# A change to a kernel

A Trainium2 kernel in raw Bass. Each change is traced through the code before it is run; then its result is given, and at the end why.

## The inputs

From the reference program:

~~~python
D_MODEL = 1024
BATCH = 1
SEQ = 512
DEPTH = 1
DEC_BATCH = 8
DEC_SEQ = 1
PAST_LEN = 2048
PAGE_SIZE = 128
HEAD_DIM = 64
MIX_WIDTH = D_MODEL
A_WIDTH = MIX_WIDTH // 2
A_GROUPS = A_WIDTH // HEAD_DIM
CHUNK = 128
B_WIDTH = MIX_WIDTH - A_WIDTH
B_HEADS = B_WIDTH // HEAD_DIM
KV_HEADS = 2
Q_PER_KV = B_HEADS // KV_HEADS
KV_WIDTH = KV_HEADS * HEAD_DIM
WINDOW = 128
IN_WIDTH = 2 * A_WIDTH + B_WIDTH + 2 * KV_WIDTH
N_EXPERTS = 32
TOP_K = 4
D_FF = D_MODEL
SWIGLU_ALPHA = 1.702
SWIGLU_LIMIT = 7.0
PLE_DIM = 256
MOE_BLOCK = 128
EPS = 1e-5
kernel_name = 'hymba_gmlp_swa_sink_moe_ple_step'
_drawn_inputs = setup_inputs
def setup_inputs(seed: int = 0) -> dict:
    key = jax.random.key(seed)
    ks = iter(jax.random.split(key, 32))
    def nrm(shape, scale):
        return scale * jax.random.normal(next(ks), shape, jnp.float32)
    L = DEPTH
    w = min(WINDOW, PAST_LEN)
    return {
        'x_prompt': nrm((BATCH, SEQ, D_MODEL), 1.0),
        'x_sample': nrm((DEC_BATCH, DEC_SEQ, D_MODEL), 1.0),
        'cache_swa_k': nrm((L, DEC_BATCH, w, KV_HEADS, HEAD_DIM), 1.0),
        'cache_swa_v': nrm((L, DEC_BATCH, w, KV_HEADS, HEAD_DIM), 1.0),
        'p_prompt': nrm((L, BATCH, SEQ, PLE_DIM), 1.0),
        'p_sample': nrm((L, DEC_BATCH, DEC_SEQ, PLE_DIM), 1.0),
        'g_mix': 1.0 + nrm((L, D_MODEL), 0.05),
        'w_in': nrm((L, D_MODEL, IN_WIDTH), D_MODEL ** -0.5),
        'ln_v_g': 1.0 + nrm((L, A_WIDTH), 0.05),
        'ln_v_b': nrm((L, A_WIDTH), 0.02),
        'w_sp': nrm((L, A_GROUPS, CHUNK, CHUNK), CHUNK ** -0.5),
        'b_sp': 1.0 + nrm((L, A_GROUPS, CHUNK), 0.05),
        'sinks': nrm((L, B_HEADS), 0.5),
        'g_out_a': 1.0 + nrm((L, A_WIDTH), 0.05),
        'g_out_b': 1.0 + nrm((L, B_WIDTH), 0.05),
        'w_o': nrm((L, MIX_WIDTH, D_MODEL), MIX_WIDTH ** -0.5),
        'g_moe': 1.0 + nrm((L, D_MODEL), 0.05),
        'w_router': nrm((L, D_MODEL, N_EXPERTS), D_MODEL ** -0.5),
        'b_router': nrm((L, N_EXPERTS), 0.01),
        'w_gu': nrm((L, N_EXPERTS, D_MODEL, 2 * D_FF), D_MODEL ** -0.5),
        'b_gu': nrm((L, N_EXPERTS, 2 * D_FF), 0.02),
        'w_dn': nrm((L, N_EXPERTS, D_FF, D_MODEL), D_FF ** -0.5),
        'b_dn': nrm((L, N_EXPERTS, D_MODEL), 0.02),
        'g_ple': 1.0 + nrm((L, D_MODEL), 0.05),
        'w_ple_gate': nrm((L, D_MODEL, D_MODEL), D_MODEL ** -0.5),
        'w_ple_proj': nrm((L, PLE_DIM, D_MODEL), PLE_DIM ** -0.5),
        'g_final': 1.0 + nrm((D_MODEL,), 0.05),
    }
def setup_inputs(seed=0):
    import zlib
    import numpy as np
    out = dict(_drawn_inputs(seed))
    spreads = {}
    factors = {'ln_v_b': 2.88, 'b_gu': 6.982, 'b_dn': 8.0, 'g_ple': 8.0}
    for name, (base, spread) in spreads.items():
        noise = np.random.default_rng([zlib.crc32(name.encode()), seed]).standard_normal(out[name].shape)
        drawn = base * np.exp(spread * noise) if base else spread * noise
        out[name] = __import__('jax').numpy.asarray(drawn.astype(out[name].dtype))
    for name, factor in factors.items():
        out[name] = (out[name] * factor).astype(out[name].dtype)
    return out
~~~

## The kernel

This version passes the check below. Parts that the changes do not touch are left out, as marked.

~~~python
import math
from contextlib import ExitStack
import concourse.bass as bass
from concourse import mybir
F32 = mybir.dt.float32
F32R = mybir.dt.float32r
I32 = mybir.dt.int32
U32 = mybir.dt.uint32
ALU = mybir.AluOpType
ACT = mybir.ActivationFunctionType
AX = mybir.AxisListType.X
P = 128
# ... lines 13 to 20 left out
        self.count, self.grows, self.turn, self.last = {}, {}, 0, None
    def __call__(self, instruction, sem=None):
        sem = self.step if sem is None else sem
        instruction.then_inc(sem, 1)
        self.count[sem] = self.count.get(sem, 0) + 1
        self.last = sem
        return instruction
    def on(self, engine):
        self.engine = engine
        return self
    def settle(self):
        sem = self.last
        self.engine.wait_ge(sem, self.turn * self.grows.get(sem, 0) + self.count[sem])
    def enter_loop(self, turn, grows):
        self.turn, self.grows, self.entry = turn, grows, dict(self.count)
    def leave_loop(self, turns):
        for sem, n in self.count.items():
            assert n - self.entry.get(sem, 0) == self.grows.get(sem, 0), (sem, n - self.entry.get(sem, 0))
        self.count = dict(self.entry)
        self.turn = turns
# ... lines 41 to 46 left out
def hybrid_layer(nc, x_prompt, x_sample, cache_k, cache_v, p_prompt, p_sample, g_mix, w_in, ln_v_g,
# ... lines 48 to 50 left out
    SEQ, D = x_prompt.shape[1:]
    NS = x_sample.shape[0]
    NT = SEQ // P
    TILES = NT + 1
    ROWS = [P] * NT + [NS]
    TOK = SEQ + NS
    KC = D // P
    HALFK = KC // 2
    G, CH = w_sp.shape[1:3]
    HD = cache_k.shape[-1]
    KV = cache_k.shape[3]
    AW = G * HD
    H = sinks.shape[1]
    HG = H // KV
    BW = H * HD
    KVW = KV * HD
    E = w_router.shape[2]
    TOPK = 4
    PLE = w_ple_proj.shape[1]
    PC = PLE // P
    CB = 512
    OVER = TOPK * TOK // (P + 1)
    NBMAX = E + OVER
    TABLE = (NBMAX + 2) * P
    NOWHERE = 1 << 20
    assert CH == P and AW == CB and BW == CB and D == 2 * CB and KC == 8 and TOK * TOPK < NOWHERE
    SLOPES = [2.0 ** (-8.0 * (h + 1) / H) for h in range(H)]
    LEAD = 3
    TILE_B = KC * CB * 4
    HALF_B = TILE_B // 2
    RAW = -(-nc.sbuf_base // 64) * 64
    SPLIT = RAW + 6 * TILE_B
    MAIN = SPLIT + 2 * LEAD * HALF_B
    SIDE = RAW + 4 * TILE_B
    XT_B = KC * TOK * 4
    def at(name, shape, dt, offset):
        return nc.alloc_sbuf_tensor_at(name, shape, dt, offset=offset)
# ... lines 88 to 90 left out
    uq = at("uq", [P, TILES, 2 * CB], F32, MAIN + 2 * XT_B)
    va = at("va", [P, TILES, CB], F32, MAIN + 2 * XT_B + TILES * 2 * CB * 4)
    keep = MAIN + 2 * XT_B + TILES * 3 * CB * 4
    ident = at("ident", [P, P], F32, keep)
    gates = at("gates", [P, TILES, TOPK], F32, keep + 512)
    gate_table = at("gate_table", [P, TILES, E], F32, keep + 640)
# ... lines 97 to 99 left out
    def sem(name):
        return ctx.enter_context(nc.semaphore(name))
    def dram(name, shape, dt):
        return nc.dram_tensor(name, shape, dt, kind="Internal").ap()
    hn_rows = dram("hn_rows", [TOK, D], F32)
# ... lines 105 to 107 left out
    bias_rows = dram("bias_rows", [2, 4, E, CB], F32)
    bank = ctx.enter_context(nc.psum_tensor("bank", [P, 8, 512], F32))
# ... lines 110 to 119 left out
    w_dn_v = w_dn[0].rearrange("e (c p) n -> e p c n", p=P)
# ... lines 121 to 132 left out
    v_nat = at("v_nat", [P, TILES, KVW], F32, SIDE + 24576 + TILES * KVW * 4)
# ... lines 134 to 139 left out
    sink_b = at("sink_b", [P, H], F32, small + 704)
# ... lines 141 to 145 left out
    dist_f = at("dist_f", [P, 2 * P], F32, SIDE + 13312)
    alibi = at("alibi", [P, H, 2 * P], F32, SIDE)
    xT_hi = at("xT_hi", [P, KC, TOK], F32R, MAIN)
    xT_lo = at("xT_lo", [P, KC, TOK], F32R, MAIN + XT_B)
    NQ = 4
# ... lines 151 to 165 left out
    pool_steps, act_steps, dve_steps = (Signals(None, sem(n)) for n in ("pool_step", "act_step", "dve_step"))
    PAIRS = 4
    LOOP = SPLIT + 2 * PAIRS * HALF_B
    w_slot = [at(f"w_slot_{s}", [P, 2 * D], F32, RAW + s * HALF_B) for s in range(12)]
    pair_hi = [at(f"pair_hi_{s}", [P, 2 * D], F32R, SPLIT + 2 * s * HALF_B) for s in range(PAIRS)]
    pair_lo = [at(f"pair_lo_{s}", [P, 2 * D], F32R, SPLIT + (2 * s + 1) * HALF_B) for s in range(PAIRS)]
    w_landed = [sem(f"w_landed_{s}") for s in range(8)] + x_landed[0:4]
# ... lines 173 to 208 left out
    o_hi, o_lo, mix_done, y_ss, y_normed = (sem(n) for n in ("o_hi", "o_lo", "mix_done", "y_ss", "y_normed"))
# ... lines 210 to 230 left out
    def scratch(name, shape, dt=F32):
        nonlocal o
        size = 4
        for n in shape[1:]:
            size *= n
        t = at(name, shape, dt, o)
        o += -(-size // 32) * 32
        return t
    kT = scratch("kT", [P, SEQ])
    qT = scratch("qT", [P, NT, HG, P])
# ... lines 241 to 252 left out
    ysT = scratch("ysT", [P, HG, NS])
# ... lines 254 to 260 stand in the diff
    wspT_banked, wspT_ready, gate_done, gate_read = sem("wspT_banked"), sem("wspT_ready"), sem("gate_done"), sem("gate_read")
    kT_banked, kT_ready, qT_banked, qT_ready, ksT_banked, ksT_ready = (sem("kT_banked"), sem("kT_ready"),
        sem("qT_banked"), sem("qT_ready"), sem("ksT_banked"), sem("ksT_ready"))
    score_done, score_read, max_ready, exp_ready = sem("score_done"), sem("score_read"), sem("max_ready"), sem("exp_ready")
    pT_ready, pv_done, pv_read = sem("pT_ready"), sem("pv_done"), sem("pv_read")
# ... lines 266 to 273 left out
        R, st = ROWS[t], stat[0:ROWS[t], 8 * t:8 * t + 8]
        mine.settle()
        mine(nc.scalar.activation(y_junk[0:R, :], uq[0:R, t, j * CB:(j + 1) * CB], ACT.Square, accum_out=st[:, j:j + 1]))
    def y_root(t):
        st = stat[0:ROWS[t], 8 * t:8 * t + 8]
        nc.scalar.activation(st[:, 0:2], st[:, 0:2], ACT.Sqrt, scale=1.0 / CB, bias=EPS).then_inc(y_ss, 1)
    def y_norm(dve, mine, t):
        R, st = ROWS[t], stat[0:ROWS[t], 8 * t:8 * t + 8]
# ... lines 282 to 284 left out
        for j in range(2):
            part = uq[0:R, t, j * CB:(j + 1) * CB]
# ... lines 287 to 294 stand in the diff
    def s_score_bank(g):
        return bank[:, 1 + 6 * g, 0:NS * HG]
# ... lines 297 to 302 left out
    iota_e = scratch("iota_e", [P, E])
    iota_128e = scratch("iota_128e", [P, E])
    iota_i = scratch("iota_i", [P, E], I32)
    before = scratch("before", [P, P])
    ones = scratch("ones", [P, P])
    h_stat = scratch("h_stat", [P, 8 * TILES])
    gsum = scratch("gsum", [P, 2 * TILES])
    total = scratch("total", [P, E])
    extra = [scratch(f"extra_{i}", [P, E]) for i in range(3)]
    token_place = scratch("token_place", [P, TILES, TOPK, 2], I32)
    slot_i = scratch("slot_i", [P, TILES, TOPK], I32)
    slot_f = scratch("slot_f", [P, TILES, TOPK])
    beyond_i = scratch("beyond_i", [P, TILES, TOPK], I32)
# ... lines 316 to 320 left out
    onehot = scratch("onehot", [P, TILES, TOPK, E])
    chosen = scratch("chosen", [P, TILES, E])
# ... lines 323 to 328 stand in the diff
    top_f = scratch("top_f", [P, TILES, TOPK])
    beyond = scratch("beyond", [P, TILES, E])
    assert o <= small
    hn = [at(f"hn_{i}", [P, D], F32, MAIN + 2 * XT_B + TILES * 2 * CB * 4 + i * D * 4) for i in range(2)]
    NB2 = OVER + 2
    product_prod = at("product_prod", [P, TILES * TOPK, E], F32, SIDE + 8192)
    owner = at("owner", [1, NB2, E], F32, SIDE + 12288)
    owner_f = at("owner_f", [1, NB2], F32, SIDE + 12288 + NB2 * E * 4)
    iota_b = at("iota_b", [1, NB2], F32, SIDE + 12288 + NB2 * E * 4 + 128)
    LATE = MAIN + 2 * XT_B + TILES * 2 * CB * 4 + 2 * D * 4 + 512
    block_expert = at("block_expert", [1, NBMAX + 2], I32, LATE)
# ... lines 340 to 346 stand in the diff
    hn_stored, h_stored = [sem(f"hn_stored_{i}") for i in range(2)], sem("h_stored")
    route_consts, gate_in, gate_exp, chosen_ready, count_done, slots_ready, slots_stored = (sem(n) for n in (
        "route_consts", "gate_in", "gate_exp", "chosen_ready", "count_done", "slots_ready", "slots_stored"))
    placed, place_read, extra_known, beyond_ready = sem("placed"), sem("place_read"), sem("extra_known"), sem("beyond_ready")
# ... lines 351 to 357 left out
        R = ROWS[t]
# ... lines 359 to 365 left out
    def choose(dve, mine, t):
        R = ROWS[t]
# ... lines 368 to 381 left out
        if 0 < t < NT:
            mine.settle()
            mine(nc.vector.tensor_tensor(chosen_sum[:, t, :], chosen_sum[:, t - 1, :] if t > 1 else chosen[:, 0, :],
                                         chosen[:, t, :], ALU.add), chosen_ready)
    def place(dve, mine, t):
# ... lines 387 to 394 stand in the diff
                                     ALU.mult))
# ... lines 396 to 404 left out
    xg = scratch("xg", [P, D])
# ... lines 406 to 413 left out
    bias_sb = scratch("bias_sb", [P, 2 * D], F32R)
    ones_r = scratch("ones_r", [P, P], F32R)
    idx_in = scratch("idx_in", [P, 2], I32)
# ... lines 417 to 419 left out
    hi_ready, lo_ready, half_used = sem("hi_ready"), sem("lo_ready"), sem("half_used")
    xg_clear, ones_ready, xg_landed, bias_landed, idx_in_landed, idx_out_landed, y_stored = (sem(n) for n in (
        "xg_clear", "ones_ready", "xg_landed", "bias_landed", "idx_in_landed", "idx_out_landed", "y_stored"))
    xg_turned, xg_hi_ready, xg_lo_ready = sem("xg_turned"), sem("xg_hi_ready"), sem("xg_lo_ready")
    acts_turned, aT_hi_ready, aT_lo_ready = sem("acts_turned"), sem("aT_hi_ready"), sem("aT_lo_ready")
    gate_ready, up_read, acts_ready, y_ready = sem("gate_ready"), sem("up_read"), sem("acts_ready"), sem("y_ready")
    def piece(b, k):
        return k if isinstance(b, int) and b == 0 else 12 * b - 4 + k
# ... lines 428 to 484 left out
    with nc.Block() as block:
        @block.sync
        def _(sp):
# ... lines 488 to 526 left out
            for t in range(TILES):
                sp.wait_ge(h_ready, 2 * t + 2)
                sp.dma_start(rows_of(h_rows, t), uq[0:ROWS[t], t, :]).then_inc(h_stored, 16)
                if t == 0:
                    sp.dma_start(x_res[NT], x_s).then_inc(x_res_landed[0], 16)
                if t == NT:
# ... lines 533 to 542 stand in the diff
                    sp.wait_ge(hi_ready, piece(b - 1, c) + 1)
                    sp.wait_ge(lo_ready, piece(b - 1, c) + 1)
                    sp.dma_start(w_slot[c][:], gate_up_rows(e, c)).then_inc(w_landed[c], 16)
            def down(b):
                e = expert_of(sp, b)
                for j in range(4):
                    sp.wait_ge(hi_ready, piece(b, 8 + j) + 1)
                    sp.wait_ge(lo_ready, piece(b, 8 + j) + 1)
                    sp.dma_start(w_slot[8 + j][:], down_rows(e, j)).then_inc(w_landed[8 + j], 16)
            sp.wait_ge(extra_known, 1)
# ... lines 553 to 558 stand in the diff
            sp.wait_ge(half_used, piece(nb - 1, 0) + 1)
# ... lines 560 to 562 left out
            for w in range(2):
                sp.wait_ge(hi_ready, piece(nb - 1, 2 * w + 1) + 1)
                sp.wait_ge(lo_ready, piece(nb - 1, 2 * w + 1) + 1)
                sp.dma_start(raw[w][:], w_pg_v[:, :, w * CB:(w + 1) * CB]).then_inc(raw_landed[w], 16)
            sp.wait_ge(hi_ready, piece(nb - 1, 5) + 1)
# ... lines 568 to 590 left out
        def _(pool):
# ... lines 592 to 608 left out
            pool.dma_start(sink_b[:], sinks[0:1, :].to_broadcast([P, H])).then_inc(consts_landed, 16)
            pool.wait_ge(consts_landed, 16 * (7 + NS))
            nc.gpsimd.affine_select(out=wsp[:], in_=wsp[:], compare_op=ALU.is_ge, fill=0.0, base=0,
                                    pattern=[[0, G], [-1, P]], channel_multiplier=1).then_inc(wsp_cut, 1)
# ... lines 613 to 615 left out
            mine(nc.gpsimd.tensor_copy(dist_f[:], dist_i[:]))
# ... lines 617 to 623 stand in the diff
            mine.settle()
            nc.gpsimd.affine_select(out=alibi[:], in_=alibi[:], compare_op=ALU.is_ge, fill=NEG, base=-1,
                                    pattern=[[0, H], [1, 2 * P]], channel_multiplier=-1).then_inc(alibi_ready, 1)
# ... lines 627 to 630 left out
            nc.gpsimd.iota(dist_s[:, 0:1].bitcast(I32), pattern=[[0, 1]], base=P - 1, channel_multiplier=-1).then_inc(iota_ready, 1)
# ... lines 632 to 636 left out
            pool.wait_ge(score_read, len(UNITS))
# ... lines 638 to 641 left out
            mine.settle()
# ... lines 643 to 656 stand in the diff
                pool.wait_ge(beyond_ready, 1)
                for t in range(TILES):
                    scatter(t, beyond_i)
                pool.wait_ge(slots_stored, 2 * 16 * TILES * TOPK)
# ... lines 661 to 682 stand in the diff
                pool.dma_start(idx_out[:], slot_table[bass.ds(b * P, P), :] if not isinstance(b, int)
# ... lines 684 to 686 left out
                pool.sem_inc(indices_seen, 1)
# ... lines 688 to 698 stand in the diff
            fetch(2)
            bias(2)
# ... lines 701 to 709 left out
        def _(act):
# ... lines 711 to 755 left out
            def q_turned(n):
                act.wait_ge(qT_banked, n + 1)
                nc.scalar.activation(qT[:, n, :, :], bank[:, 4 + n, :], ACT.Copy).then_inc(qT_ready, 1)
            def wsp_turned(j):
                act.wait_ge(wspT_banked, j + 1)
# ... lines 761 to 767 stand in the diff
                for i in range(HG):
                    nc.scalar.activation(pr[:, i, lo:2 * P], pr[:, i, lo:2 * P], ACT.Exp, bias=st[:, 1, i:i + 1],
# ... lines 770 to 776 stand in the diff
                else:
                    nc.scalar.activation(pT[:], bank[:, 6:8, :], ACT.Copy).then_inc(pT_ready, 1)
            def s_keys_turned(j):
                act.wait_ge(ksT_banked, j + 1)
                nc.scalar.activation(ksT[:, 4 * j:4 * j + 4, :], S_SLOT, ACT.Copy).then_inc(ksT_ready, 1)
# ... lines 782 to 909 left out
            def hi(b, k, down=0):
                act.wait_ge(w_landed[k + down], landed(b, k + down))
                if not isinstance(b, int) or piece(b, k) >= PAIRS:
                    act.wait_ge(half_used, piece(b, k) - PAIRS + 1)
                nc.scalar.activation(pair_hi[pair(b, k)][:], w_slot[k + down][:], ACT.Copy).then_inc(hi_ready, 1)
            def x_hi(b):
                act.wait_ge(xg_turned, b + 1)
                for j in range(2):
                    last = nc.scalar.activation(xg_hi[:, 4 * j:4 * j + 4, :], bank[:, 6 + j, :], ACT.Copy)
                last.then_inc(xg_hi_ready, 1)
# ... lines 920 to 936 left out
            def turn(b, down):
                if down:
                    a_hi(b - 1)
                for k in range(PAIRS, 8):
                    hi(b, k)
                if down:
                    for k in range(8, 11):
                        hi(b, k)
                gate(b)
                if down:
                    hi(b, 11)
                x_hi(b + 1)
            def ahead(b):
                for k in range(PAIRS):
# ... lines 951 to 962 stand in the diff
            with act.Fori(2, nb - 1) as b:
# ... lines 964 to 1066 left out
        def _(dve):
# ... lines 1068 to 1098 left out
            mine.settle()
            mine(nc.vector.tensor_scalar(bias_s[:], slope_s[:], dist_s[:, 1:2], None, ALU.mult))
# ... lines 1101 to 1125 stand in the diff
                mine.settle()
                mine(nc.vector.reciprocal(st[:, 5, :], st[:, 4, :]))
# ... lines 1128 to 1135 stand in the diff
                mine(nc.vector.bn_stats(bnst[0:R, t, :], va[0:R, t, :]))
# ... lines 1137 to 1261 left out
            dve.wait_ge(route_consts, 1)
# ... lines 1263 to 1268 stand in the diff
            for t in range(1, TILES):
# ... lines 1270 to 1280 left out
            mine.settle()
# ... lines 1282 to 1288 stand in the diff
                mine.settle()
                mine(nc.vector.scalar_tensor_tensor(extra[0][:], total[:], float(j * P), extra[0][:], ALU.is_gt, ALU.add))
            mine.settle()
            mine(nc.vector.tensor_tensor_scan(extra[1][:], ones[:, 0:E], extra[0][:], 0.0, ALU.mult, ALU.add))
# ... lines 1293 to 1325 stand in the diff
            def lo(b, k, down=0):
                dve.wait_ge(hi_ready, piece(b, k) + 1)
                mine(nc.vector.tensor_tensor(pair_lo[pair(b, k)][:], w_slot[k + down][:],
                                             pair_hi[pair(b, k)][:].bitcast(F32), ALU.subtract), lo_ready)
            def x_lo(b):
                dve.wait_ge(xg_hi_ready, b + 1)
                for j in range(2):
                    last = nc.vector.tensor_tensor(xg_lo[:, 4 * j:4 * j + 4, :], bank[:, 6 + j, :],
                                                   xg_hi[:, 4 * j:4 * j + 4, :].bitcast(F32), ALU.subtract)
                mine(last, xg_lo_ready)
# ... lines 1336 to 1341 left out
            def clamp(b):
                dve.wait_ge(half_used, piece(b, 7) + 1)
                for p in range(2):
                    mine(nc.vector.tensor_scalar(up_sb[:, p * CB:(p + 1) * CB], bank[:, 2 + p, :], 1.0 - LIMIT, 1.0 + LIMIT,
                                                 ALU.max, ALU.min), up_read)
            def activate(b):
                if not isinstance(b, int) or b >= 1:
                    dve.wait_ge(acts_turned, b)
                for p in range(2):
                    dve.wait_ge(gate_ready, 2 * b + p + 1)
                    dve.wait_ge(up_read, 2 * b + p + 1)
                    cols = slice(p * CB, (p + 1) * CB)
                    mine(nc.vector.scalar_tensor_tensor(acts[:, cols], gate_sb[:, cols], GATE_MAX, up_sb[:, cols],
                                                        ALU.min, ALU.mult), acts_ready)
            def turn(b, down):
                if down:
                    a_lo(b - 1)
                for k in range(PAIRS, 8):
                    lo(b, k)
                if down:
                    for k in range(8, 11):
                        lo(b, k)
                clamp(b)
                activate(b)
                if down:
                    lo(b, 11)
                x_lo(b + 1)
# ... lines 1369 to 1372 left out
            dve.wait_ge(hn_stored[1], 32)
# ... lines 1374 to 1398 stand in the diff
                ahead(b)
                turn(b, True)
# ... lines 1401 to 1503 left out
        def _(pe):
# ... lines 1505 to 1541 left out
            def turn_wsp(j):
# ... lines 1543 to 1546 left out
                for g in range(4 * j, 4 * j + 4):
# ... lines 1548 to 1554 stand in the diff
                    pe.wait_ge(kT_ready, 1)
# ... lines 1556 to 1568 stand in the diff
                else:
                    pe.wait_ge(qT_ready, NT)
                js = (1,) if n == 0 else (0, 1)
                for i in range(HG):
                    for jj, j in enumerate(js):
                        x = i * len(js) + jj
                        last = nc.tensor.transpose(bank[:, 6 + x // 4, (x % 4) * P:(x % 4 + 1) * P],
# ... lines 1576 to 1582 stand in the diff
                else:
                    pe.wait_ge(pv_read, u)
                js = (1,) if n == 0 else (0, 1)
# ... lines 1586 to 1592 stand in the diff
                if j == 0:
# ... lines 1594 to 1763 left out
            def positions(t):
                R, here = ROWS[t], chosen[0:ROWS[t], t, :]
                earlier = chosen[:, 0, :] if t <= 1 else chosen_sum[:, t - 1, :]
                if t == 0:
                    pe.wait_ge(route_consts, 1)
                else:
                    pe.wait_ge(place_read, t)
# ... lines 1771 to 1773 left out
                nc.tensor.matmul(bank[0:R, 7, 0:E], before[0:R, 0:R], here, start=t == 0, stop=True).then_inc(placed, 1)
# ... lines 1775 to 1780 stand in the diff
            mixed(0, 1)
# ... lines 1782 to 1796 left out
            positions(NT - 1)
# ... lines 1798 to 1803 stand in the diff
                pe.wait_ge(xg_landed, 16 * (b + 1))
                if not isinstance(b, int) or b >= 2:
# ... lines 1806 to 1810 left out
                last.then_inc(xg_turned, 1)
# ... lines 1812 to 1820 left out
            def gate_up(b):
                if not isinstance(b, int) or b >= 1:
                    pe.wait_ge(gate_ready, 2 * b)
# ... lines 1824 to 1830 stand in the diff
                    w_hi, w_lo = pair_hi[pair(b, c)], pair_lo[pair(b, c)]
                    pe.wait_ge(hi_ready, piece(b, c) + 1)
# ... lines 1833 to 1835 left out
                    pe.wait_ge(lo_ready, piece(b, c) + 1)
# ... lines 1837 to 1977 left out
def kernel(**inputs):
# ... lines 1979 to 1988 left out
    L, B, S, D = inputs['p_prompt'].shape[0], *inputs['x_prompt'].shape
    _, DB, W, KV, HD = inputs['cache_swa_k'].shape
# ... lines 1991 to 1999 left out
~~~

## The check

Each version is built for the chip and then run in the instruction-level simulator with its race detector on. The run must end, and the outputs must be finite and agree with the reference within bounds. A version can fail by a data race, a semaphore race, a deadlock, NaN or inf, wrong values, a read of memory that it has not written, or a refusal by the build. The simulator fills memory that was never written with NaN and refuses most reads of bytes that still belong to an earlier tile. The race detector takes semaphore waits and drains, with what follows from them, as order. Queue order serves between TensorE's matmuls and transposes, except in the row-tile case below; on another engine it does not order a compute instruction's write after an earlier compute instruction's read, whatever the distance. It also counts as data races, when nothing orders them, two engines on one PSUM bank and 32-partition quadrant, reads included; two matmuls from different row tiles of one tiling mode into one bank and quadrant; and two Pool instructions in which different Q7 cores both read or both write the same 16 partitions, the cores being counted from each operand's start partition. A wait on an engine's compute instruction covers its earlier compute instructions. Most reads of SBUF or PSUM bytes last written under another tensor's name are refused, padding included.

## Change 1, to the kernel above

~~~diff
--- before.py
+++ after.py
@@ -254,7 +254,8 @@
     k_win = scratch("k_win", [P, NS, KVW])
     assert o <= SIDE, o - SIDE
     v_win = at("v_win", [P, NS, KVW], F32, SIDE + 8192)
-    UNITS = [(n, g) for n in range(NT) for g in range(KV)]
+    HP = HG // KV
+    UNITS = [(n, p) for n in range(NT) for p in range(HG // HP)]
     LASTU = len(UNITS) - 1
     iota_ready, alibi_ready = sem("iota_ready"), sem("alibi_ready")
     win_landed, a_out = sem("win_landed"), sem("a_out")
@@ -287,8 +288,11 @@
             ins = nc.vector.scalar_tensor_tensor(part, part, st[:, 2 + j:3 + j], gain_o[0:R, j * CB:(j + 1) * CB],
                                                  ALU.mult, ALU.mult)
             mine(ins, y_normed if j == 1 else None)
+    def head_place(h):
+        g, i = divmod(h, HG)
+        return i // HP * HG + g * HP + i % HP
     def score_banks(u):
-        return bank[:, 4:6, :].rearrange("p b (i s) -> p (b i) s", s=2 * P)
+        return bank[:, 4:6, :].rearrange("p g (i s) -> p g i s", s=2 * P)
     def o_bank(u):
         return bank[:, 0, (u % 2) * HG * HD:(u % 2 + 1) * HG * HD].rearrange("p (i d) -> p i d", i=HG)
     S_SLOT = bank[:, 1, :]
@@ -323,6 +327,11 @@
     slot_e = scratch("slot_e", [P, TILES, E])
     chosen_sum = scratch("chosen_sum", [P, NT, E])
     logits = scratch("logits", [P, TILES, E])
+    in_first = scratch("in_first", [P, TILES, P])
+    iota_p = at("iota_p", [P, P], F32, SIDE + 16384)
+    iota_pi = at("iota_pi", [P, P], I32, SIDE + 16384 + 512)
+    token_from = at("token_from", [P, TILES], F32, SIDE + 16384 + 1024)
+    token_i = at("token_i", [P, TILES], I32, SIDE + 16384 + 1088)
     to_place = scratch("to_place", [P, TOPK, E])
     top = scratch("top", [P, TILES, 8])
     top_i = scratch("top_i", [P, TILES, 8], U32)
@@ -340,7 +349,7 @@
     n_extra = at("n_extra", [1, 1], I32, LATE + 256)
     any_extra = at("any_extra", [1, 1], I32, LATE + 288)
     x_res_landed, router_landed = [sem(f"x_res_landed_{t}") for t in range(NT)], sem("router_landed")
-    ys_ready, routed, scattered = sem("ys_ready"), sem("routed"), sem("scattered")
+    ys_ready, routed, scattered, bias_clear = sem("ys_ready"), sem("routed"), sem("scattered"), sem("bias_clear")
     yT_banked, yT_hi, yT_lo, h_ready = sem("yT_banked"), sem("yT_hi"), sem("yT_lo"), sem("h_ready")
     h_ss, hn_ready, hnT_banked, hnT_ready, logit_done, logit_read = (sem("h_ss"), sem("hn_ready"), sem("hnT_banked"),
         sem("hnT_ready"), sem("logit_done"), sem("logit_read"))
@@ -387,8 +396,13 @@
         R = ROWS[t]
         dve.wait_ge(placed, t + 1)
         mine(nc.vector.tensor_scalar(beyond[0:R, t, :], bank[0:R, 7, 0:E], float(P), float(NOWHERE), ALU.is_ge, ALU.mult))
-        mine(nc.vector.tensor_tensor(slot_e[0:R, t, :], bank[0:R, 7, 0:E], iota_128e[0:R, :], ALU.add), place_read)
+        mine(nc.vector.tensor_tensor(slot_e[0:R, t, :], bank[0:R, 7, 0:E], iota_128e[0:R, :], ALU.add))
         mine.settle()
+        mine(nc.vector.tensor_scalar(in_first[0:R, t, :], iota_p[0:R, :], slot_e[0:R, t, 0:1], chosen[0:R, t, 0:1],
+                                     ALU.is_equal, ALU.mult), place_read)
+        if t == NT:
+            dve.wait_ge(count_done, 2)
+            mine(nc.vector.tensor_scalar(idx_in[:, 0:1], bank[:, 0, 0:1], float(NOWHERE), None, ALU.add), xg_clear)
         mine(nc.vector.tensor_tensor(logits[0:R, t, :], slot_e[0:R, t, :], beyond[0:R, t, :], ALU.add))
         mine.settle()
         mine(nc.vector.tensor_tensor(to_place[0:R], onehot[0:R, t], logits[0:R, t, :].unsqueeze(1).to_broadcast([R, TOPK, E]),
@@ -533,10 +547,6 @@
                     expert0(range(4, 8))
                 sp.wait_ge(hn_ready, t + 1)
                 sp.dma_start(rows_of(hn_rows, t), hn[t % 2][0:ROWS[t], :]).then_inc(hn_stored[t % 2], 16)
-            sp.wait_ge(routed, 1)
-            sp.wait_ge(scattered, 1)
-            for j in range(4):
-                sp.dma_start(w_slot[8 + j][:], w_dn_v[0, :, 2 * j:2 * j + 2, :]).then_inc(w_landed[8 + j], 16)
             def gate_up(b):
                 e = expert_of(sp, b)
                 for c in range(8):
@@ -553,6 +563,10 @@
             nb = blocks(sp)
             sp.wait_ge(xg_landed, 16)
             gate_up(1)
+            sp.wait_ge(routed, 2)
+            sp.wait_ge(scattered, 1)
+            for j in range(4):
+                sp.dma_start(w_slot[8 + j][:], w_dn_v[0, :, 2 * j:2 * j + 2, :]).then_inc(w_landed[8 + j], 16)
             with sp.Fori(2, nb) as b:
                 gate_up(b)
                 down(b - 1)
@@ -617,7 +631,7 @@
             mine.settle()
             pool.wait_ge(x_ss, TILES)
             for h in range(H):
-                mine(nc.gpsimd.tensor_scalar(alibi[:, h, :], dist_f[:], -SLOPES[h], None, ALU.mult))
+                mine(nc.gpsimd.tensor_scalar(alibi[:, head_place(h), :], dist_f[:], -SLOPES[h], None, ALU.mult))
             mine.settle()
             mine(nc.gpsimd.affine_select(out=alibi[:], in_=alibi[:], compare_op=ALU.is_ge, fill=NEG, base=P,
                                          pattern=[[0, H], [-1, 2 * P]], channel_multiplier=1))
@@ -643,14 +657,29 @@
             nc.gpsimd.memset(ones[:], 1.0)
             nc.gpsimd.affine_select(out=before[:], in_=before[:], compare_op=ALU.is_ge, fill=0.0, base=-1,
                                     pattern=[[1, P]], channel_multiplier=-1).then_inc(route_consts, 1)
+            pool.wait_ge(y_normed, TILES)
+            mine(nc.gpsimd.iota(iota_pi[:], pattern=[[1, P]], base=0, channel_multiplier=0))
+            nc.gpsimd.iota(token_i[:], pattern=[[P, TILES]], base=-NOWHERE, channel_multiplier=1).then_inc(route_consts, 1)
             def scatter(t, slots):
                 for k in range(TOPK):
                     pool.indirect_dma_start(slot_table, bass.IndirectOffsetOnAxis(slots[0:ROWS[t], t, k:k + 1], 0),
                                             token_place[0:ROWS[t], t, k, :], None, bounds_check=TABLE - 1,
                                             oob_is_err=False).then_inc(slots_stored, 16)
-            for t in range(TILES):
+            for t in range(NT):
                 pool.wait_ge(slots_ready, t + 1)
                 scatter(t, slot_i)
+            last_token, last_row = pool.to_reg(TOK - 1), pool.to_reg(TOPK * TOK - 1)
+            pool.wait_ge(xg_clear, 1)
+            for i in range(2):
+                pool.wait_ge(hn_stored[i], 16 * len(range(i, TILES, 2)))
+            pool.wait_ge(xg_clear, 2)
+            pool.indirect_dma_start(xg[:], None, hn_rows, bass.IndirectOffsetOnAxis(idx_in[:, 0:1], 0),
+                                    bounds_check=last_token, oob_is_err=False).then_inc(xg_landed, 16)
+            pool.wait_ge(slots_ready, TILES)
+            scatter(NT, slot_i)
+            pool.wait_ge(bias_clear, 1)
+            pool.dma_start(bias_sb[0:2, :].rearrange("s (q n) -> s q n", q=NQ).bitcast(F32),
+                           bias_rows[:, :, 0, :]).then_inc(bias_landed, 16)
             pool.wait_ge(extra_known, 1)
             some = pool.value_load(any_extra[0:1, 0:1], min_val=0, max_val=1)
             with pool.If(some > 0):
@@ -661,22 +690,18 @@
             pool.wait_ge(slots_stored, 16 * TILES * TOPK)
             pool.sem_inc(scattered, 1)
             nb = blocks(pool)
-            last_token, last_row = pool.to_reg(TOK - 1), pool.to_reg(TOPK * TOK - 1)
             def fetch(b):
                 pool.dma_start(idx_in[:], slot_table[b * P:(b + 1) * P, :] if isinstance(b, int)
                                else slot_table[bass.ds(b * P, P), :]).then_inc(idx_in_landed, 16)
-                pool.wait_ge(idx_in_landed, 16 * (b + 1))
-                if not isinstance(b, int) or b >= 1:
-                    pool.wait_ge(xg_turned, b)
+                pool.wait_ge(idx_in_landed, 16 * b)
+                pool.wait_ge(xg_turned, b)
                 pool.sem_inc(indices_seen, 1)
                 pool.indirect_dma_start(xg[:], None, hn_rows, bass.IndirectOffsetOnAxis(idx_in[:, 0:1], 0),
                                         bounds_check=last_token, oob_is_err=False).then_inc(xg_landed, 16)
-                if not isinstance(b, int) or b >= 1:
-                    pool.wait_ge(xg_landed, 16 * (b + 1))
+                pool.wait_ge(xg_landed, 16 * (b + 1))
             def bias(b):
                 e = expert_of(pool, b)
-                if not isinstance(b, int) or b >= 1:
-                    pool.wait_ge(half_used, piece(b - 1, 0) + 1)
+                pool.wait_ge(half_used, piece(b - 1, 0) + 1)
                 pool.dma_start(bias_sb[0:2, :].rearrange("s (q n) -> s q n", q=NQ).bitcast(F32),
                                bias_rows[:, :, e, :]).then_inc(bias_landed, 16)
             def store(b):
@@ -688,11 +713,6 @@
                 pool.indirect_dma_start(expert_rows, bass.IndirectOffsetOnAxis(idx_out[:, 1:2], 0), y_sb[:], None,
                                         bounds_check=last_row, oob_is_err=False).then_inc(y_stored, 16)
                 pool.wait_ge(y_stored, 16 * (b + 1))
-            pool.wait_ge(xg_clear, 1)
-            for i in range(2):
-                pool.wait_ge(hn_stored[i], 16 * len(range(i, TILES, 2)))
-            fetch(0)
-            bias(0)
             pool.wait_ge(xg_landed, 16)
             fetch(1)
             bias(1)
@@ -761,7 +781,7 @@
                 act.wait_ge(alibi_ready, 1)
                 nc.scalar.activation(wspT[:, 4 * j:4 * j + 4, :], bank[:, j, :], ACT.Copy).then_inc(wspT_ready, 1)
             def exps(u):
-                n, g = UNITS[u]
+                n, p = UNITS[u]
                 lo = P if n == 0 else 0
                 st, pr = m_[u % 3], probs[u % 2]
                 act.wait_ge(max_ready, u + 1)
@@ -770,7 +790,7 @@
                                          accum_out=st[:, 3, i:i + 1])
                 nc.scalar.activation(st[:, 2, :], st[:, 2, :], ACT.Exp).then_inc(exp_ready, 1)
             def probs_turned(u):
-                n, g = UNITS[u]
+                n, p = UNITS[u]
                 act.wait_ge(pT_banked, u + 1)
                 if n == 0:
                     nc.scalar.activation(pT[:, 0:HG, :], bank[:, 6, :], ACT.Copy).then_inc(pT_ready, 1)
@@ -951,12 +971,17 @@
                     hi(b, k)
             act.wait_ge(mix_done, 2 * TILES)
             act.wait_ge(h_stored, 16 * TILES)
+            for i in range(2):
+                act.wait_ge(hn_stored[i], 16 * len(range(i, TILES, 2)))
+            nc.scalar.activation(bias_sb[:].rearrange("p (n c) -> p n c", c=P), ident[:].unsqueeze(1).to_broadcast([P, 2 * D // P, P]),
+                                 ACT.Copy, scale=0.0).then_inc(bias_clear, 1)
             hi(0, 0)
+            hi(0, 1)
+            x_hi(0)
+            hi(0, 2)
+            hi(0, 3)
             act.wait_ge(gate_in, 1)
             nc.scalar.activation(gates[:], gates[:], ACT.Exp).then_inc(gate_exp, 1)
-            for k in range(1, PAIRS):
-                hi(0, k)
-            x_hi(0)
             turn(0, False)
             ahead(1)
             turn(1, True)
@@ -1101,25 +1126,28 @@
             dve.wait_ge(consts_landed, 16 * (7 + NS))
             dve.wait_ge(alibi_ready, 1)
             def scores(u):
-                n, g = UNITS[u]
+                n, p = UNITS[u]
                 lo = P if n == 0 else 0
                 st, pr = m_[u % 3], probs[u % 2]
                 dve.wait_ge(score_done, u + 1)
                 if u >= 2:
                     dve.wait_ge(pT_banked, u - 1)
-                mine(nc.vector.scalar_tensor_tensor(pr[:, :, lo:2 * P], score_banks(u)[:, :, lo:2 * P], HD ** -0.5,
-                     alibi[:, g * HG:(g + 1) * HG, lo:2 * P], ALU.mult, ALU.add), score_read)
+                mine(nc.vector.scalar_tensor_tensor(pr[:].rearrange("p (g i) s -> p g i s", g=KV)[:, :, :, lo:2 * P],
+                     score_banks(u)[:, :, :, lo:2 * P], HD ** -0.5,
+                     alibi[:, p * HG:(p + 1) * HG, lo:2 * P].rearrange("p (g i) s -> p g i s", g=KV),
+                     ALU.mult, ALU.add), score_read)
                 mine.settle()
                 mine(nc.vector.tensor_reduce(st[:, 0, :], pr[:, :, lo:2 * P], AX, ALU.max))
                 mine.settle()
-                sk = sink_b[:, g * HG:(g + 1) * HG]
-                mine(nc.vector.tensor_tensor(st[:, 0, :], st[:, 0, :], sk, ALU.max))
+                sk = sink_b[:].rearrange("p (g i) -> p g i", g=KV)[:, :, p * HP:(p + 1) * HP]
+                by_group = [st[:, x, :].rearrange("p (g i) -> p g i", g=KV) for x in range(3)]
+                mine(nc.vector.tensor_tensor(by_group[0], by_group[0], sk, ALU.max))
                 mine.settle()
                 mine(nc.vector.tensor_scalar(st[:, 1, :], st[:, 0, :], -1.0, None, ALU.mult))
                 mine.settle()
-                mine(nc.vector.tensor_tensor(st[:, 2, :], sk, st[:, 1, :], ALU.add), max_ready)
+                mine(nc.vector.tensor_tensor(by_group[2], sk, by_group[1], ALU.add), max_ready)
             def values(u):
-                n, g = UNITS[u]
+                n, p = UNITS[u]
                 st = m_[u % 3]
                 dve.wait_ge(exp_ready, u + 1)
                 mine(nc.vector.tensor_tensor(st[:, 4, :], st[:, 3, :], st[:, 2, :], ALU.add))
@@ -1128,8 +1156,10 @@
                 mine.settle()
                 dve.wait_ge(pv_done, u + 1)
                 mine(nc.vector.tensor_tensor(
-                    uq[:, n, CB + g * HG * HD:CB + (g + 1) * HG * HD].rearrange("p (i d) -> p i d", i=HG),
-                    o_bank(u), st[:, 5, :].unsqueeze(2).to_broadcast([P, HG, HD]), ALU.mult), pv_read)
+                    uq[:, n, CB:2 * CB].rearrange("p (g i d) -> p g i d", g=KV, i=HG)[:, :, p * HP:(p + 1) * HP, :],
+                    o_bank(u).rearrange("p (g i) d -> p g i d", g=KV),
+                    st[:, 5, :].rearrange("p (g i) -> p g i", g=KV).unsqueeze(3).to_broadcast([P, KV, HP, HD]),
+                    ALU.mult), pv_read)
             def v_stats(t):
                 R = ROWS[t]
                 dve.wait_ge(z_read, 2 * TILES + t + 1)
@@ -1263,6 +1293,9 @@
             mine(nc.vector.tensor_copy(iota_e[:], iota_i[:]))
             mine.settle()
             mine(nc.vector.tensor_scalar(iota_128e[:], iota_e[:], float(P), None, ALU.mult))
+            dve.wait_ge(route_consts, 2)
+            mine(nc.vector.tensor_copy(iota_p[:], iota_pi[:]))
+            mine(nc.vector.tensor_copy(token_from[:], token_i[:]))
             h_add(0, 1)
             h_norm(0)
             y_low(NT)
@@ -1282,7 +1315,7 @@
             mine(nc.vector.tensor_tensor(gates[:], top[:, :, 0:TOPK], top[:, :, 0:1].to_broadcast([P, TILES, TOPK]),
                                          ALU.subtract), gate_in)
             dve.wait_ge(count_done, 1)
-            mine(nc.vector.tensor_copy(total[:], bank[:, 6, 0:E]))
+            mine(nc.vector.tensor_copy(total[:], bank[:, 1, 0:E]))
             mine.settle()
             mine(nc.vector.tensor_scalar(extra[0][:], total[:], float(P), None, ALU.is_gt))
             for j in range(2, -(-TOK // P)):
@@ -1293,33 +1326,49 @@
             mine.settle()
             mine(nc.vector.tensor_copy(n_extra[:], extra[1][0:1, E - 1:E]))
             mine(nc.vector.tensor_scalar(any_extra[:], extra[1][0:1, E - 1:E], 1.0, None, ALU.min), extra_known)
-            mine(nc.vector.tensor_tensor(extra[2][:], extra[1][:], extra[0][:], ALU.subtract))
-            mine.settle()
-            mine(nc.vector.tensor_tensor(extra[2][:], extra[2][:], iota_e[:], ALU.subtract))
-            mine.settle()
-            mine(nc.vector.tensor_scalar(extra[2][:], extra[2][:], float(P), float((E - 1) * P), ALU.mult, ALU.add))
-            mine.settle()
-            mine(nc.vector.tensor_tensor(slot_e[:], slot_e[:], extra[2][:].unsqueeze(1).to_broadcast([P, TILES, E]), ALU.add))
-            mine.settle()
-            mine(nc.vector.tensor_tensor(slot_e[:], slot_e[:], beyond[:], ALU.subtract))
-            mine.settle()
-            mine(nc.vector.tensor_scalar(slot_e[:], slot_e[:], float(NOWHERE), None, ALU.add))
-            mine.settle()
-            mine(nc.vector.tensor_tensor(product_prod[:].rearrange("p (t k) e -> p t k e", k=TOPK), onehot[:],
-                                         slot_e[:].unsqueeze(2).to_broadcast([P, TILES, TOPK, E]), ALU.mult))
-            mine.settle()
-            mine(nc.vector.tensor_reduce(slot_f[:], product_prod[:].rearrange("p (t k) e -> p t k e", k=TOPK), AX, ALU.add))
-            mine.settle()
-            mine(nc.vector.tensor_copy(beyond_i[:], slot_f[:]), beyond_ready)
-            mine(nc.vector.tensor_scalar(iota_b[:], iota_e[0:1, 0:NB2], 1.0, None, ALU.mult))
-            mine.settle()
-            mine(nc.vector.tensor_tensor(owner[:], iota_b[:].unsqueeze(2).to_broadcast([1, NB2, E]),
-                                         extra[1][0:1, :].unsqueeze(1).to_broadcast([1, NB2, E]), ALU.is_ge))
-            mine.settle()
-            mine(nc.vector.tensor_reduce(owner_f[:], owner[:], AX, ALU.add))
-            mine.settle()
-            mine(nc.vector.tensor_copy(block_expert[0:1, 0:E], iota_i[0:1, :]))
-            mine(nc.vector.tensor_scalar(block_expert[0:1, E:], owner_f[:], float(E - 1), None, ALU.min))
+            def places_beyond(mine):
+                mine(nc.vector.tensor_tensor(extra[2][:], extra[1][:], extra[0][:], ALU.subtract))
+                mine.settle()
+                mine(nc.vector.tensor_tensor(extra[2][:], extra[2][:], iota_e[:], ALU.subtract))
+                mine.settle()
+                mine(nc.vector.tensor_scalar(extra[2][:], extra[2][:], float(P), float((E - 1) * P), ALU.mult, ALU.add))
+                mine.settle()
+                mine(nc.vector.tensor_tensor(slot_e[:], slot_e[:], extra[2][:].unsqueeze(1).to_broadcast([P, TILES, E]), ALU.add))
+                mine.settle()
+                mine(nc.vector.tensor_tensor(slot_e[:], slot_e[:], beyond[:], ALU.subtract))
+                mine.settle()
+                mine(nc.vector.tensor_scalar(slot_e[:], slot_e[:], float(NOWHERE), None, ALU.add))
+                mine.settle()
+                mine(nc.vector.tensor_tensor(product_prod[:].rearrange("p (t k) e -> p t k e", k=TOPK), onehot[:],
+                                             slot_e[:].unsqueeze(2).to_broadcast([P, TILES, TOPK, E]), ALU.mult))
+                mine.settle()
+                mine(nc.vector.tensor_reduce(slot_f[:], product_prod[:].rearrange("p (t k) e -> p t k e", k=TOPK), AX, ALU.add))
+                mine.settle()
+                mine(nc.vector.tensor_copy(beyond_i[:], slot_f[:]), beyond_ready)
+            def owners(mine):
+                mine(nc.vector.tensor_scalar(iota_b[:], iota_e[0:1, 0:NB2], 1.0, None, ALU.mult))
+                mine.settle()
+                mine(nc.vector.tensor_tensor(owner[:], iota_b[:].unsqueeze(2).to_broadcast([1, NB2, E]),
+                                             extra[1][0:1, :].unsqueeze(1).to_broadcast([1, NB2, E]), ALU.is_ge))
+                mine.settle()
+                mine(nc.vector.tensor_reduce(owner_f[:], owner[:], AX, ALU.add))
+                mine.settle()
+                mine(nc.vector.tensor_copy(block_expert[0:1, 0:E], iota_i[0:1, :]))
+                mine(nc.vector.tensor_scalar(block_expert[0:1, E:], owner_f[:], float(E - 1), None, ALU.min), routed)
+            def gate_values(mine):
+                dve.wait_ge(gate_exp, 1)
+                mine(nc.vector.tensor_reduce(gsum[:, 0:TILES], gates[:], AX, ALU.add))
+                mine.settle()
+                mine(nc.vector.reciprocal(gsum[:, TILES:2 * TILES], gsum[:, 0:TILES]))
+                mine.settle()
+                mine(nc.vector.tensor_tensor(gates[:], gates[:], gsum[:, TILES:2 * TILES].unsqueeze(2).to_broadcast([P, TILES, TOPK]),
+                                             ALU.mult))
+                mine.settle()
+                mine(nc.vector.tensor_tensor(product_prod[:], onehot[:].rearrange("p t k e -> p (t k) e"),
+                                             gates[:].rearrange("p t k -> p (t k)").unsqueeze(2).to_broadcast([P, TILES * TOPK, E]),
+                                             ALU.mult))
+                mine.settle()
+                mine(nc.vector.tensor_reduce(gate_table[:], product_prod[:].rearrange("p (t k) e -> p t e k", k=TOPK), AX, ALU.add), routed)
             loop_steps = Signals(dve, e_dve)
             mine = loop_steps
             nb = blocks(dve)
@@ -1374,25 +1423,19 @@
             mine(nc.vector.memset(ones_r[:].bitcast(F32), 1.0), ones_ready)
             lo(0, 0)
             lo(0, 1)
-            mine = dve_steps.on(dve)
-            dve.wait_ge(gate_exp, 1)
-            mine(nc.vector.tensor_reduce(gsum[:, 0:TILES], gates[:], AX, ALU.add))
-            mine.settle()
-            mine(nc.vector.reciprocal(gsum[:, TILES:2 * TILES], gsum[:, 0:TILES]))
-            mine.settle()
-            mine(nc.vector.tensor_tensor(gates[:], gates[:], gsum[:, TILES:2 * TILES].unsqueeze(2).to_broadcast([P, TILES, TOPK]),
-                                         ALU.mult))
-            mine.settle()
-            mine(nc.vector.tensor_tensor(product_prod[:], onehot[:].rearrange("p t k e -> p (t k) e"),
-                                         gates[:].rearrange("p t k -> p (t k)").unsqueeze(2).to_broadcast([P, TILES * TOPK, E]),
-                                         ALU.mult))
-            mine.settle()
-            mine(nc.vector.tensor_reduce(gate_table[:], product_prod[:].rearrange("p (t k) e -> p t e k", k=TOPK), AX, ALU.add), routed)
-            mine = loop_steps
+            x_lo(0)
             lo(0, 2)
             lo(0, 3)
-            x_lo(0)
-            turn(0, False)
+            places_beyond(dve_steps.on(dve))
+            lo(0, 4)
+            owners(dve_steps.on(dve))
+            lo(0, 5)
+            gate_values(dve_steps.on(dve))
+            lo(0, 6)
+            lo(0, 7)
+            clamp(0)
+            activate(0)
+            x_lo(1)
             ahead(1)
             turn(1, True)
             with dve.Fori(2, nb - 1) as b:
@@ -1548,7 +1591,7 @@
                     last = nc.tensor.transpose(bank[:, j, (g % 4) * P:(g % 4 + 1) * P], wsp[:, g, :], ident[:])
                 last.then_inc(wspT_banked, 1)
             def scores(u):
-                n, g = UNITS[u]
+                n, p = UNITS[u]
                 lo = P if n == 0 else 0
                 if u == 0:
                     pe.wait_ge(qT_ready, 2)
@@ -1556,13 +1599,15 @@
                 else:
                     pe.wait_ge(qT_ready, NT)
                     pe.wait_ge(score_read, u)
-                for i in range(HG):
-                    last = nc.tensor.matmul(score_banks(u)[:, i, lo:2 * P], qT[g * HD:(g + 1) * HD, n, i, :],
-                                            kT[g * HD:(g + 1) * HD, (n - 1) * P + lo:(n + 1) * P],
-                                            start=True, stop=True)
+                for i in range(HP):
+                    for kv in range(KV):
+                        last = nc.tensor.matmul(score_banks(u)[:, kv, i, lo:2 * P],
+                                                qT[kv * HD:(kv + 1) * HD, n, p * HP + i, :],
+                                                kT[kv * HD:(kv + 1) * HD, (n - 1) * P + lo:(n + 1) * P],
+                                                start=True, stop=True)
                 last.then_inc(score_done, 1)
             def turn(u):
-                n, g = UNITS[u]
+                n, p = UNITS[u]
                 pe.wait_ge(exp_ready, u + 1)
                 if u >= 1:
                     pe.wait_ge(pT_ready, u)
@@ -1576,7 +1621,7 @@
                                                    probs[u % 2][:, i, j * P:(j + 1) * P], ident[:])
                 last.then_inc(pT_banked, 1)
             def values(u):
-                n, g = UNITS[u]
+                n, p = UNITS[u]
                 pe.wait_ge(pT_ready, u + 1)
                 if u == 0:
                     pe.wait_ge(wspT_ready, 1)
@@ -1586,7 +1631,7 @@
                 for i in range(HG):
                     for jj, j in enumerate(js):
                         last = nc.tensor.matmul(o_bank(u)[:, i, :], pT[:, i * len(js) + jj, :],
-                                                v_nat[:, n - 1 + j, g * HD:(g + 1) * HD],
+                                                v_nat[:, n - 1 + j, i // HP * HD:(i // HP + 1) * HD],
                                                 start=jj == 0, stop=j == 1)
                 last.then_inc(pv_done, 1)
             def s_turn_keys(j):
@@ -1775,6 +1820,13 @@
                 if t == NT:
                     nc.tensor.matmul(bank[:, 1, 0:E], ones[:], earlier, start=True, stop=False)
                     nc.tensor.matmul(bank[:, 1, 0:E], ones[0:R, :], here, start=False, stop=True).then_inc(count_done, 1)
+            def first_rows():
+                for t in range(TILES):
+                    R = ROWS[t]
+                    pe.wait_ge(place_read, t + 1)
+                    last = nc.tensor.matmul(bank[:, 0, 0:1], in_first[0:R, t, :], token_from[0:R, t:t + 1],
+                                            start=t == 0, stop=t == NT)
+                last.then_inc(count_done, 1)
             turn_y(0)
             turn_y(1)
             mixed(0, 0)
@@ -1798,6 +1850,7 @@
             turn_h(NT)
             route(NT)
             positions(NT)
+            first_rows()
             pe.wait_ge(extra_known, 1)
             nb = blocks(pe)
             def turn_x(b):
@@ -1824,7 +1877,7 @@
                     pe.wait_ge(up_read, 2 * b)
                 pe.wait_ge(bias_landed, 16 * (b + 1))
                 for n in range(4):
-                    nc.tensor.matmul(bank[:, n, :], ones_r[0:2, :], bias_sb[0:2, n * CB:(n + 1) * CB], start=True, stop=False)
+                    nc.tensor.matmul(bank[:, n, :], ones_r[:], bias_sb[:, n * CB:(n + 1) * CB], start=True, stop=False)
                 pe.wait_ge(xg_hi_ready, b + 1)
                 pe.wait_ge(xg_lo_ready, b + 1)
                 for c in range(KC):
~~~

### Trace

1. Hunks in order.
- UNITS becomes (n, p), with HP = HG // KV = 2.
- `head_place`, and `score_banks` as [p, g, i, s] over banks 4 and 5.
- New `in_first` (scratch), and `iota_p`, `iota_pi`, `token_from`, `token_i` at SIDE+16384.
- Semaphore `bias_clear`.
- `place`: `place_read` moves to a new `in_first` instruction; tile NT also writes `idx_in` from bank 0 and increments `xg_clear`.
- SP: the expert-0 down load moves behind `gate_up(1)` and waits `routed` 2.
- Pool: alibi order, two iotas, early block-0 gather and bias, `fetch(0)`/`bias(0)` removed.
- ACT: clears `bias_sb`, reorders block 0.
- DVE: attention views; `total` from bank 1; routing tail split into three functions among the `lo` calls.
- PE: scores per (i, kv), `v_nat` columns, `first_rows` in bank 0, bias matmul with K=128.

2. Attention indices. H=8, KV=2, HG=4, HP=2. Head 6 is g=1, i=2, so `head_place` gives 1*4+1*2+0 = 6; head 4 gives 0+2+0 = 2. Unit p reads alibi p*4..p*4+3, viewed (g i): g*2+ii holds head g*4+p*2+ii. PE writes `score_banks(u)[:, kv, i]` from `qT[kv*HD.., n, p*HP+i]`, the same head. `sk` slices heads g*4+p*2+i. `values` takes `v_nat` columns i//2 and DVE stores to (g, p*HP+i). All five orders agree.

3. Do the two row tiles (partitions 0 and 64) now meet in one bank? kv=0 writes bank 4 and kv=1 bank 5, because "p g (i s)" keeps g as the bank. Different row tiles go to different banks. Each slice is at most 256 columns, with start and stop both True, so a later `start` in the bank only clears bits. `score_done` rides on the last matmul, and the Trainium skill (TensorE page) has matmuls complete in program order. Unit 0 waits `qT_ready` 2, whose copies free banks 4 and 5; later units wait `score_read` u. Closed.

4. Are the new views legal? The score op has three free dims (2, 2, 128 or 256) with one PSUM tensor input; the `values` op is [P,2,2,64] in each operand. In the `values` op three free dims fit a three-dimensional pattern; in the score op g and i are evenly spaced in all three operands (g step 512, i step 256), so they amount to one dim of 4. The `sk` and `by_group` slices have two.

5. `total` moves from bank 6 to bank 1. The printed PE lines `nc.tensor.matmul(bank[:, 1, 0:E], ones[:], earlier...` write bank 1 and increment `count_done`. So the old read took other finite contents; about 65 tokens per expert means no overflow blocks, and a small value there gives the same zero extras. The new read is the right one.

6. The `in_first` sum. `iota_p == slot_e[:, t, 0]` times `chosen[:, t, 0]`: for expert 0 `iota_128e` is 0, so row s marks the token with place s. `first_rows` multiplies by `token_from` = token - 2^20, and the DVE adds 2^20: a full row yields the token, an empty row 2^20, which exceeds `last_token`. Magnitudes stay below 2^24, exact in fp32. Places 128 and above match no iota. Values hold.

7. Does `place(NT)` deadlock? DVE increments `place_read` to 5, then waits `count_done` 2. PE: `positions(NT)` waits `place_read` 4 and gives `count_done` 1; `first_rows` waits `place_read` 1 to 5 and gives 2. No cycle. The later `count_done` 1 wait is already satisfied.

8. Bank 0 around `first_rows`. DVE's earlier reads are covered by `place_read`. The DVE read precedes `xg_clear`; Pool waits `xg_clear` 2 before the bias DMA, and `gate_up(0)` waits `bias_landed` 16 before writing bank 0. The bank 1 read precedes `extra_known`, which PE waits for. Ordered.

9. Who writes and reads the iota constants? Pool waits `y_normed` 5, writes `iota_pi` and `token_i`, then `route_consts` reaches 2; DVE waits 2 and copies. Could DVE block before its last `y_norm`? The wait is followed by `h_add(0, 1)`, `h_norm(0)`, `y_low(NT)`; `y_low(NT)` uses the transposed result of tile NT, so that norm lies earlier. `place` settles before reading `iota_p`; PE's read of `token_from` follows `place_read`. The former owner of SIDE+16384 is in left-out lines; the `y_normed` wait fits a gain used by `y_norm`.

10. Is `idx_in` written over a live `hn`? HALF_B = 8192, so LOOP = MAIN+16384. `hn` covers MAIN+53760 to MAIN+61952. If the eight omitted lines before `bias_sb` are [P, D] tensors, `bias_sb` is MAIN+53248 to 61440, `ones_r` ends at 61952, and `idx_in` starts there, in the 512-byte gap before LATE. The printed wait `hn_stored[1], 32` before the `ones_r` memset agrees with that layout. Old `va` tile 4 there was consumed before the h phase. The gather reads column 0 only, which was written under the name `idx_in`.

11. `bias_sb` now has 128 rows read. ACT writes ident*0 over all of it after `h_stored`, both `hn_stored` and `mix_done`; Pool waits `bias_clear` before the two-row DMA, and PE waits `bias_landed`. Later DMAs touch rows 0 and 1 only, so zeros persist; `ones_r` is memset in full. Could PE still transpose `hn` when ACT writes? `mix_done` does not cover `turn_h(NT)`; which engine copies hnT out is left out. If it is ACT, its earlier wait covers the read. A residual doubt.

12. Pool counts. Block-0 gather: `xg_landed` 16. `fetch(1)` follows that wait, so `idx_in` is free; `idx_in_landed` 16, 32, ... equals 16*b with `fetch(0)` gone. `xg_clear` is incremented twice on the DVE queue; the left-out xg memset supplies the other one, since the old wait was 1. `slots_stored` totals are unchanged. `indices_seen` has one increment fewer; no printed wait uses it.

13. The deferred DVE tail. `places_beyond` comes after `lo(0,3)` and `x_lo(0)`, which need the gather, already issued before Pool's `extra_known`. `lo(0,4)` needs `half_used` 1, hence `bias_landed` 16, also issued earlier. `gate_values` needs `gate_exp`, which ACT issues before `turn(0)`. Pool's `beyond_ready` wait blocks none of these. No cycle.

14. `block_expert` is now later. SP waits `routed` 2 (owners, then gate_table) before its loop. Pool's `bias(2)` waits `half_used` 9, needing `lo(0,7)`, which is behind `owners`. `gate_up(1)` and Pool's `bias(1)` call `expert_of` with an int; its body is left out. If it loaded the table, `bias(1)` (only `half_used` 1) would race; blocks below E are their own expert, and a constant is the natural form.

15. `w_slot[8..11]` covers SIDE to SIDE+32768, with `product_prod`, `owner` and `iota_p`. `routed` 2 covers DVE's use, and through `count_done` PE's; `scattered` covers Pool's. `gate_up(1)` first needs `lo(0,7)`, independent of those slots. In `product_prod` the reduce is settled before `gate_values` rewrites it. Closed.

16. Space: `in_first` adds 2560 bytes per partition; the start of the scratch area is left out, so the total cannot be formed.

17. Weighing: no printed line fails. The riskiest new access is the early `idx_in` write and gather, closed by `pool.wait_ge(xg_clear, 2)`. The doubts are `expert_of` for an int and the hnT reader. The forecast is a pass.

Verdict before the run: it passes the check (chance of passing: 77 in 100).

### Result

The version failed with a data race.

~~~text
RaceCondition: Single-core race (core 0)
READ(n_extra_180) without proper synchronization with prior op WRITE(n_extra_180) which is DVE instruction #289, but this READ is only synchronized with DVE instructions through #288.
Prior Instruction I-2369 : DVE TensorCopy wait:S[dve_step]>=152 out=[dt.int32@n_extra_180_set:[[1, 1], [1, 1]]] in=[dt.float32@extra_1_150_set+31:[[32, 1], [1, 1]]]  update:S[dve_step]++1
Current Instruction I-2372 : DVE TensorLoad out=[R[DVE_tmp_load_n_extra_180_2371]] in=[dt.int32@n_extra_180_set:[[1, 1], [1, 1]]] 
~~~

## Trying a fix

The message names a read of `n_extra` by a DVE TensorLoad, after the DVE TensorCopy #289 that writes it; the read is ordered only behind #288. The write is `mine(nc.vector.tensor_copy(n_extra[:], extra[1][0:1, E - 1:E]))`, which waits `dve_step` 152 and increments it. The load very likely stands in the left-out body of `blocks(dve)`. Before the change, the settles of the `extra[2]`, `slot_e` and `block_expert` chain stood between the two. The change moved that chain into `places_beyond` and `owners`, called later, so `nb = blocks(dve)` now follows the `any_extra` write with no wait. Queue order does not serve. SP, Pool and PE all wait `extra_known`; DVE alone does not. The repair must wait for the copy before the load; settling on `any_extra`, the next DVE instruction, covers both scalars and leaves the deferral intact.

~~~diff
--- before.py
+++ after.py
@@ -1370,4 +1370,5 @@
                 mine.settle()
                 mine(nc.vector.tensor_reduce(gate_table[:], product_prod[:].rearrange("p (t k) e -> p t e k", k=TOPK), AX, ALU.add), routed)
+            mine.settle()
             loop_steps = Signals(dve, e_dve)
             mine = loop_steps
~~~

At that line `mine` is still `dve_steps`, whose last semaphore is `extra_known` with count 1, so the settle waits for `any_extra` and with it the earlier `n_extra` copy. Nothing else must happen first, so no deadlock arises, and no count or space changes. The open risk is a second fault hidden so far: the new `xg_clear` count against left-out settles, the earlier `hnT` reader, or `expert_of`. A pass is somewhat more likely than not. Chance of passing: 72 in 100.

The patched version passed the check.

The run confirms that the missing order was the DVE's own wait before `nb = blocks(dve)`; it was not run on a chip. The patch cures the fault and keeps the deferral, giving up only issue of the `n_extra` load before `any_extra` completes. "DVE alone does not" claims too much: what ACT waits for before its block count is not printed. That the load stands in `blocks(dve)` is a guess at a left-out body, marked as likely.

## Why change 1 failed

The deciding rule is the check's: on DVE, queue order does not make an earlier write visible to a later read, and a register load counts as a read. A wait on a later compute instruction of the same engine covers the write. Before the change, the first settle of the inline tail, after the `extra[2]` subtract, gave that cover. A `def` emits nothing, so it left with the tail.

A chip would likely be harmed (not run). The Trainium skill (PSUM page) says a sequencer-only instruction waits for earlier ones to be dispatched, not completed, and its VectorE page lists register ops among those the sequencer handles alone. A stale `n_extra` could give DVE a different loop count from the other engines.

The trace in hindsight. Step 13 went wrong. It examined the deferred tail only for cycles ("No cycle") and never asked what the tail's settles had ordered while they stood inline. No step visited `nb = blocks(dve)` on the DVE queue, although the diff prints it as context directly after the new `def`s.

The printed code showed the danger. `extra_known` marks `n_extra` and `any_extra` as written, and PE has `pe.wait_ge(extra_known, 1)` immediately before `nb = blocks(pe)`. DVE had nothing of the kind in the failing version. Listing the instructions DVE really issues after the `n_extra` copy leaves `any_extra` and then the block count.

Step 5 also overreached: that bank 6 held finite contents giving zero extras was asserted, not derived from printed lines. Step 14 leaned on the `half_used` wait in `bias`, but that wait stands after `e = expert_of(pool, b)`, so it does not order a table read made in the same call; it orders only those of later calls. Step 17 was wrong as well: it found that "no printed line fails" and took the early gather for the riskiest access, while the `n_extra` write stood before the block count with no settle between them. The doubts in steps 11 and 14 (the hnT reader, `expert_of` with an int) did not decide this run. The patched version leaves those lines alone and passes the check.

To carry over. When inline work on an engine whose queue order does not serve is moved to a later place, list the waits that leave with it and check which earlier access each was ordering before a later access that stays, register loads for loop bounds included.
